# A change to a kernel

A Trainium2 kernel in raw Bass. Each change is traced through the code before it is run; then its result is given, and at the end why.

## The inputs

From the reference program:

~~~python
D_MODEL = 1024
BATCH = 1
SEQ = 256
DEPTH = 2
CHUNK = 64
Q_BLOCK = 128
RMS_EPS = 1e-6
FOX_HEADS = 4
FOX_HEAD_DIM = 64
DSA_HEADS = 4
DSA_HEAD_DIM = 64
DSA_KV_RANK = 128
IDX_HEADS = 8
IDX_HEAD_DIM = 32
IDX_TOPK = 256
RWKV_HEADS = 8
RWKV_HEAD_DIM = 64
RWKV_W_LORA = 64
RWKV_A_LORA = 64
RWKV_V_LORA = 32
RWKV_G_LORA = 128
RWKV_LN_EPS = 64e-5
FOX_W = FOX_HEADS * FOX_HEAD_DIM
DSA_W = DSA_HEADS * DSA_HEAD_DIM
RWKV_W = RWKV_HEADS * RWKV_HEAD_DIM
N_BRANCH = 3
GATE_W = N_BRANCH * D_MODEL
D_FF_DENSE = 2816
N_EXPERTS = 8
TOP_K_EXPERTS = 2
D_FF_EXPERT = 3584
FOX_COLS = (FOX_W, FOX_W, FOX_W, FOX_HEADS)
DSA_COLS = (DSA_W, DSA_KV_RANK, IDX_HEADS * IDX_HEAD_DIM, IDX_HEAD_DIM, IDX_HEADS)
RWKV_COLS = (RWKV_W, RWKV_W, RWKV_W, RWKV_W_LORA, RWKV_A_LORA, RWKV_G_LORA)
FOX_IN = sum(FOX_COLS)
DSA_IN = sum(DSA_COLS)
RWKV_IN = sum(RWKV_COLS)
D_IN = FOX_IN + DSA_IN + RWKV_IN + GATE_W
kernel_name = "hybrid_fox_dsa_rwkv7_moe_trunk"
~~~

The reference program's inputs, by name, type and shape:

~~~text
x: float32 [1, 256, 1024]
w_in: float32 [2, 1024, 6316]
b_gate: float32 [2, 3072]
g_mix: float32 [2, 1024]
fox_f_bias: float32 [2, 4]
dsa_kv_norm: float32 [2, 128]
dsa_w_uk: float32 [2, 4, 64, 128]
dsa_w_uv: float32 [2, 4, 128, 64]
rwkv_mu: float32 [2, 1792]
rwkv_w0: float32 [2, 512]
rwkv_w_up: float32 [2, 64, 512]
rwkv_a0: float32 [2, 512]
rwkv_a_up: float32 [2, 64, 512]
rwkv_g_up: float32 [2, 128, 512]
rwkv_k_k: float32 [2, 512]
rwkv_k_a: float32 [2, 512]
rwkv_r_k: float32 [2, 8, 64]
rwkv_ln_g: float32 [2, 512]
rwkv_ln_b: float32 [2, 512]
vres_down: float32 [1, 1024, 32]
vres_mu: float32 [1, 32]
vres_up: float32 [1, 32, 512]
vres_v0: float32 [1, 512]
p_fox: float32 [2, 256, 1024]
p_dsa: float32 [2, 256, 1024]
p_rwkv: float32 [2, 512, 1024]
w_out: float32 [2, 1024, 1024]
g_ffn: float32 [2, 1024]
ffn_w_gate: float32 [1, 1024, 2816]
ffn_w_up: float32 [1, 1024, 2816]
ffn_w_down: float32 [1, 2816, 1024]
router_w: float32 [1, 1024, 8]
router_b: float32 [1, 8]
moe_w_gate: float32 [1, 8, 1024, 3584]
moe_w_up: float32 [1, 8, 1024, 3584]
moe_w_down: float32 [1, 8, 3584, 1024]
g_final: float32 [1024]
~~~

## The kernel

This version passes the check below. Parts that the changes do not touch are left out, as marked.

~~~python
from contextlib import ExitStack
import concourse.bass as bass
from concourse import mybir
F32 = mybir.dt.float32
I32 = mybir.dt.int32
ALU = mybir.AluOpType
ACT = mybir.ActivationFunctionType
AX = mybir.AxisListType.X
P = 128
D = 1024
KD = D // P
T = 256
NT = T // P
DEPTH = 2
CHUNK = 64
EPS = 1e-6
FH, DH, RH, IH = 4, 4, 8, 8
HD = 64
TOPK = min(256, T // 4)
W_FOX = FH * HD
W_DSA = DH * HD
W_RW = RH * HD
KV = 128
FOX0 = 0
DSA0 = 3 * W_FOX + FH
RW0 = DSA0 + W_DSA + KV + IH * 32 + 32 + IH
GATE0 = RW0 + 3 * W_RW + 64 + 64 + 128
FF = 2816
NE = 8
FFE = 3584
NITEM = 16
LN_EPS = 64e-5
DECAY = 0.6065306597126334
NEG = -1e30
SLOT = KD * 512
CAP = 96
NG = CAP // 32
HALVES = ((0, 512), (2048, 384))
NLOAD = 24
def trunk(nc, a, out):
    ctx = ExitStack()
    with ctx:
        base = (nc.sbuf_base + 63) // 64 * 64
        end = nc.sbuf_usable_end
        cursor = [base]
        def place(name, shape, at=None, dt=F32):
            n = 4
            for s in shape[1:]:
                n *= s
            if at is None:
                at = cursor[0]
                cursor[0] = (at + n + 31) // 32 * 32
            assert at + n <= end, (name, at + n, end)
            return nc.alloc_sbuf_tensor_at(name, shape, dt, offset=at)
        def overlay(at, limit, items):
            made = {}
            for name, shape in items:
                n = 4
                for s in shape[1:]:
                    n *= s
                made[name] = place(name, shape, at)
                at += (n + 31) // 32 * 32
                assert at <= limit, (name, at, limit)
            return made
        ident = place("ident", [P, P])
        ones = place("ones", [P, P])
        blk = place("blk", [P, P])
# ... lines 68 to 73 left out
        pidx = place("pidx", [P, 1])
        cst = place("cst", [P, 8])
        rs = place("rs", [P, T])
        VA = place("VA", [P, P])
        VB = place("VB", [P, 64])
# ... lines 79 to 96 left out
        NS, NSE = 3, 8
# ... lines 98 to 157 left out
        E = overlay(moe0, end, [("ht", [P, NT, D]), ("xg", [P, KD, CAP]), ("Ys", [P, NG, 256]),
                                ("SpT", [P, NG, T]), ("Sl", [P, NT, CAP]), ("Sp", [P, NT, NG, 4, 32]),
                                ("lg", [P, NT, NE]), ("mr", [P, NT, NE]), ("sl", [P, NT, NE]),
                                ("eqr", [P, NT, NE]), ("csr", [P, NT, NE]), ("nr", [P, 4]),
# ... lines 162 to 170 left out
        F = overlay(lora0, lora1, [("gs", [P, NG, 512]), ("av", [P, NG, 512])])
        gs, av = F["gs"], F["av"]
        aT = place("aT", [P, NG, 4, P], sq0)
        banks = [ctx.enter_context(nc.psum_tensor(f"bank{i}", [P, 512], F32)) for i in range(8)]
        def sem(name):
            return ctx.enter_context(nc.semaphore(name))
        S = {n: sem(n) for n in (
# ... lines 178 to 191 left out
        def need(eng, name, value):
            assert value > 0
            eng.wait_ge(S[name], value)
        def stepper(eng, name):
            n = [0]
            def step(ins):
                ins.then_inc(S[name], 1)
                n[0] += 1
            def sync():
                if n[0]:
                    eng.wait_ge(S[name], n[0])
            return step, sync
# ... lines 204 to 206 left out
        def open_bank(pe, name):
            b = turn[0] % 8
            turn[0] += 1
            if fills[b]:
                pe.wait_ge(bank_done[b], fills[b])
            fills[b] += 1
            filling[name] = (b, fills[b])
            return banks[b]
        def close_bank(ins, name):
            ins.then_inc(bank_full[filling[name][0]], 1)
        def take(eng, name):
            b, n = filling[name]
            eng.wait_ge(bank_full[b], n)
            return banks[b]
        def done(ins, name):
            ins.then_inc(bank_done[filling[name][0]], 1)
        def need_sb(eng, name):
            b, n = filling[name]
            eng.wait_ge(bank_done[b], n)
# ... lines 226 to 228 left out
        def open_slot(pe, name):
            s = sturn[0] % NS
            sturn[0] += 1
            loads[s] += 1
            load_at[name] = (s, loads[s])
            pe.wait_ge(slot_full[s], 16 * loads[s])
            return slots[s]
        released = {}
        def free_slot(name, bank_name):
            b, n = filling[bank_name]
            released[name] = (bank_full[b], n)
        w_in = a["w_in"]
        def c3(t, k, n):
            return t[:, 0:k * n].rearrange("p (k n) -> p k n", k=k)
        def v2(bank):
            return bank[:, :].rearrange("p (m t) -> p m t", m=2)
        def v4(bank):
            return bank[:, :].rearrange("p (m t) -> p m t", m=4)
        block = ctx.enter_context(nc.Block())
        DOWN0 = FF // 512 + 1
        GI = 2
        DI = FF // 512
        loop_fill = {}
        @block.tensor
        def _(pe):
# ... lines 254 to 269 left out
            def norm(n):
                b = open_bank(pe, f"ss{n}")
                need(pe, "sq_ready", n + 1)
                for k in range(KD):
                    ins = mm(b[:, 0:T], ones[:, :], sq[:, k, :], start=k == 0, stop=k == KD - 1)
                close_bank(ins, f"ss{n}")
                need(pe, "h_ready", KD * (n + 1))
            def unit(o, w, c, n, rhs=h, nk=KD):
                for k in range(nk):
                    ins = mm(o, w[:, k, c:c + n], rhs[:, k, :], start=k == 0, stop=k == nk - 1)
                return ins
            def pair(name, w, c, wide=P):
                b = v2(open_bank(pe, name))
                unit(b[:, 0, :], w, c, P)
                ins = unit(b[:, 1, :], w, c + P, P)
                close_bank(ins, name)
                return ins
            def tokens(o, w, c, n):
                for tt in range(NT):
                    for k in range(KD):
                        ins = mm(o[:, tt, 0:n], h[:, k, tt * P:(tt + 1) * P], w[:, k, c:c + n],
                                 start=k == 0, stop=k == KD - 1)
                return ins
# ... lines 293 to 306 left out
            for l in range(DEPTH):
                L = f"{l}"
# ... lines 309 to 610 left out
                for nm, src, nk, ready in (("pf", oF, 2, 1), ("pd", oD, 2, 2), ("pr", yT, 4, 3)):
                    if nm == "pf":
# ... lines 613 to 615 left out
                        off = 0
                    elif nm == "pd":
                        need_sb(pe, L + "do")
                        off = 2
                    else:
                        w = c3(open_slot(pe, L + "pb"), 4, D)
                        need(pe, "o_ready", l + 1)
# ... lines 623 to 632 left out
                    if nm != "pf":
                        free_slot(L + ("pa" if nm == "pd" else "pb"), f"{l}{nm}3")
                need(pe, "merged", 4 * (l + 1))
                for s in range(2):
# ... lines 637 to 644 left out
                if l == 0:
# ... lines 646 to 650 left out
                    def dense(i, nf, first, last):
# ... lines 652 to 667 left out
                        for m in range(KD):
                            for k in range(nf):
                                ins = mm(v2(banks[4 + m // 2])[:, m % 2, :], w[:, k, m * P:(m + 1) * P],
                                         hid[:, k, :], start=first and k == 0, stop=last and k == nf - 1,
                                         skip_group_check=True)
                        ins.then_inc(S["down_done"], 1)
                    for bi in range(4, 8):
                        mm(banks[bi][:, :], cst[:, 0:1].broadcast_to([P, P]), cst[:, 0:1].broadcast_to([P, 512]),
                           start=True, stop=False, skip_group_check=True).then_inc(bank_full[bi], 1)
                    with pe.Fori(0, DI) as i:
# ... lines 678 to 687 left out
            br = b[:, 0:2 * NE].rearrange("p (t e) -> p t e", t=2)
            for tt in range(NT):
                for k in range(KD):
                    mm(br[:, tt, :], h[:, k, tt * P:(tt + 1) * P], w_rt[:, k, :], start=k == 0, stop=False)
                ins = mm(br[:, tt, :], ones[0:1, :], b_rt[:, :], start=False, stop=True)
            close_bank(ins, "rt")
            for tt in range(NT):
                for g in range(2):
                    n = f"ht{tt}{g}"
                    b = v4(open_bank(pe, n))
                    for j in range(4):
                        k = 4 * g + j
                        ins = nc.tensor.transpose(b[:, j, :], h[:, k, tt * P:(tt + 1) * P], ident[:, :])
                    close_bank(ins, n)
            need(pe, "route_c", 1)
# ... lines 703 to 707 left out
            close_bank(mm(b[:, 2 * NE:3 * NE], ones[:, :], sl[:, 1, :], start=False, stop=True), "cn")
            need(pe, "route_t", 1)
            b = open_bank(pe, "it")
            mm(b[:, 0:NITEM], ecol[:, 0:1].broadcast_to([P, P]), ident[:, 0:NITEM], start=True, stop=True)
            close_bank(mm(b[:, NITEM:2 * NITEM], ecol[:, 1:2].broadcast_to([P, P]), ident[:, 0:NITEM],
                          start=True, stop=True), "it")
            for i in range(4):
                need_sb(pe, f"ht{i // 2}{i % 2}")
            while turn[0] % 8:
                turn[0] += 1
            loop_fill["e"] = (list(fills), list(loads))
            for bi in range(8):
                pe.wait_ge(bank_done[bi], fills[bi])
            pe.wait_ge(S["tab_ready"], 2)
            items = pe.value_load(tab[0:1, NITEM:NITEM + 1], min_val=1, max_val=NITEM - 1)
            def gather():
                for half in range(2):
                    b = banks[half]
                    for j in range(4):
                        m = 4 * half + j
                        for tt in range(NT):
                            ins = mm(b[:, j * CAP:(j + 1) * CAP], ht[:, tt, m * P:(m + 1) * P], Sl[:, tt, :],
                                     start=tt == 0, stop=tt == NT - 1)
                    ins.then_inc(S["xg_full"], 1)
            pe.wait_ge(S["sel_item"], 1)
            gather()
            with pe.Fori(0, items) as i:
                def slot(n):
                    si, r = n % NSE, n // NSE
                    pe.wait_ge(slot_full[si], i * 48 + 16 * (loads[si] + r + 1))
                    return slots[si]
                def project(full, n0, width, b0, free):
                    for q in range(4):
                        w = c3(slot(n0 + q), 2, 4 * width)
                        for g in range(NG):
                            if q == 0 and free is not None:
                                free(g)
                            for kk in range(2):
                                k = 2 * q + kk
                                for p in range(4):
                                    ins = mm(banks[b0 + g][32 * p:32 * p + 32, 0:width], xg[:, k, 32 * g:32 * g + 32],
                                             w[:, kk, p * width:(p + 1) * width], start=k == 0, stop=k == KD - 1)
                            if q == 3 and g < NG - 1:
                                ins.then_inc(S[full], 1)
                        ins.then_inc(S["slots_used"], 1)
                def turned(half):
                    nb_ = HALVES[half][1] // P
                    for g in range(NG):
                        pe.wait_ge(S["av_done"], i * 6 + (3 + 3 * half + g + 1))
                        for b in range(nb_):
                            ins = nc.tensor.transpose(banks[3 + g][:, b * P:(b + 1) * P], av[:, g, b * P:(b + 1) * P],
                                                      ident[:, :])
                        ins.then_inc(S["t_full"], 1)
                def down(half, n0, q):
                    nb_ = HALVES[half][1] // P
                    w = c3(slot(n0 + q), nb_, D)
                    for g in range(NG):
                        if q == 0:
                            pe.wait_ge(S["aT_done"], i * 6 + (3 * half + g + 1))
                        o = banks[7][:, 0:256] if g == 2 else banks[6][:, 256 * g:256 * g + 256]
                        for b in range(nb_):
                            for p in range(4):
                                ins = mm(o[32 * p:32 * p + 32, :], aT[:, g, b, 32 * q:32 * q + 32],
                                         w[:, b, 256 * p:256 * p + 256],
                                         start=half == 0 and q == 0 and b == 0 and g != 1,
                                         stop=half == 1 and q == 3 and b == nb_ - 1, skip_group_check=True)
                        if half == 1 and q == 3 and g == 1:
                            ins.then_inc(S["d_full"], 1)
                    ins.then_inc(S["slots_used"], 1)
                def gate_bank(g):
                    if g == 0:
                        pe.wait_ge(S["xg_done"], i * 2 + 2)
                    elif g == 2:
                        pe.wait_ge(S["x_done"], i * 4 + 1)
                def up_bank(g):
                    pe.wait_ge(S["x_done"], i * 4 + (g + 2))
                def gate_bank_again(g):
                    pe.wait_ge(S["gs_done"], i * 6 + (g + 1))
                project("gate_full", 0, 512, 0, gate_bank)
                project("up_full", 4, 512, 3, up_bank)
                project("gate_full", 8, 384, 0, gate_bank_again)
                turned(0)
                for q in range(4):
                    down(0, 12, q)
                project("up_full", 16, 384, 3, None)
                turned(1)
                for q in range(4):
                    down(1, 20, q)
                    if q == 0:
                        pe.wait_ge(S["sel_item"], i + 2)
                        gather()
                        for g in range(NG):
                            o = banks[3][:, 0:256] if g == 2 else banks[2][:, 256 * g:256 * g + 256]
                            for tt in range(NT):
                                ins = nc.tensor.transpose(o[:, tt * P:(tt + 1) * P],
                                                          Sp[:, tt, g, :, :].rearrange("p r c -> p (r c)"), ident[:, :])
                            if g:
                                ins.then_inc(S["spt_full"], 1)
                pe.wait_ge(S["spt_done"], i * 2 + 2)
                pe.wait_ge(S["ys_act"], i + 1)
                pe.wait_ge(S["ys_dve"], i + 1)
                for j in range(2):
                    for g in range(NG):
                        for p in range(4):
                            ins = mm(v2(banks[2 + p])[:, j, :], Ys[32 * p:32 * p + 32, g, j * P:(j + 1) * P],
                                     SpT[32 * p:32 * p + 32, g, :], start=g == 0, stop=g == NG - 1)
                            if j == 1 and g == NG - 1:
                                ins.then_inc(S["s_full"], 1)
            n = 2 * DEPTH
            need(pe, "sq_ready", n + 1)
            for k in range(KD):
                ins = mm(banks[7][:, 0:T], ones[:, :], sq[:, k, :], start=k == 0, stop=k == KD - 1)
            ins.then_inc(S["y_item"], 1)
            need(pe, "h_ready", KD * (n + 1))
            for tt in range(NT):
                for g in range(2):
                    b = v4(banks[2 * tt + g])
                    for j in range(4):
                        k = 4 * g + j
                        ins = nc.tensor.transpose(b[:, j, :], h[:, k, tt * P:(tt + 1) * P], ident[:, :])
                    ins.then_inc(S["yscat"], 1)
        @block.sync
        def _(sp):
            def vec(tile, row, ap):
                n = ap.shape[0]
                sp.dma_start(rows[row:row + n, tile, :], ap).then_inc(S["rows_in"], 16)
            def lk(ap):
                return ap.rearrange("l (k p) -> (l k) p", p=P)
            sp.dma_start(xt[:, :, :], a["x"][0].rearrange("(t p) d -> p t d", p=P)).then_inc(S["x_in"], 16)
            vec(0, 0, lk(a["g_mix"]))
            vec(0, 16, lk(a["g_ffn"]))
            vec(0, 32, a["g_final"].rearrange("(k p) -> k p", p=P))
# ... lines 840 to 850 left out
            sp.dma_start(b_rt[:, :], a["router_b"]).then_inc(S["rows_in"], 16)
            def load(name, width, views):
                s, n = load_at[name]
                if (s, n - 1) in before:
                    sm, v = before[(s, n - 1)]
                    sp.wait_ge(sm, v)
                for i, (dst, src) in enumerate(views(slots[s])):
                    assert i == 0
                    sp.dma_start(dst, src).then_inc(slot_full[s], 16)
            before = {load_at[n]: released[n] for n in released}
            def columns(l, c0, n):
                src = w_in[l].rearrange("(k p) n -> p k n", p=P)[:, :, c0:c0 + n]
                return lambda t: [(c3(t, KD, n), src)]
# ... lines 864 to 878 left out
            for l in range(DEPTH):
                L = f"{l}"
# ... lines 881 to 908 left out
                def branch(parts):
                    def views(t):
                        return parts(t)
                    return views
# ... lines 913 to 954 left out
            md = a["moe_w_down"][0].rearrange("e (k p) n -> e p k n", p=P)
            def expert(e, free):
                n = 0
                for t_, half in ((mg, 0), (mu, 0), (mg, 1), (md, 0), (mu, 1), (md, 1)):
                    c0, width = HALVES[half]
                    nb_ = width // P
                    for q in range(4):
                        if t_ is md:
                            r0 = c0 // P + nb_ * q
                            src = t_[bass.ds(e, 1), :, r0:r0 + nb_, :]
                            dst = c3(slots[n % NSE], nb_, D)
                        else:
                            src = t_[bass.ds(e, 1), :, 2 * q:2 * q + 2, c0:c0 + 4 * width]
                            dst = c3(slots[n % NSE], 2, 4 * width)
                        free(n)
                        sp.dma_start(dst, src.rearrange("o p k n -> (o p) k n")).then_inc(slot_full[n % NSE], 16)
                        n += 1
            def first_free(n):
                if n >= NSE:
                    sp.wait_ge(S["slots_used"], n - NSE + 1)
# ... lines 975 to 977 left out
            with sp.Fori(0, rest) as i:
                e = sp.value_load(tab[0:1, bass.ds(i + 1, 1)], min_val=0, max_val=NE - 1)
                def free(n):
                    sp.wait_ge(S["slots_used"], i * NLOAD + (NLOAD + n - NSE + 1))
                expert(e, free)
            sp.wait_ge(S["out_tok"], 4)
            sp.dma_start(out[0].rearrange("(t p) d -> p t d", p=P), xt[:, :, :]).then_inc(S["stored"], 16)
            sp.wait_ge(S["stored"], 16)
        @block.gpsimd
        def _(gp):
            count, sync = stepper(gp, "pool_step")
            def step(ins):
                count(ins)
                sync()
            sel = nc.gpsimd.affine_select
            nc.gpsimd.memset(fbias[:, :], 0.0).then_inc(S["fb_zero"], 1)
            step(nc.gpsimd.memset(ident[:, :], 0.0))
            step(nc.gpsimd.memset(ones[:, :], 1.0))
            step(nc.gpsimd.memset(blk[:, :], 0.0))
            step(nc.gpsimd.memset(upper[:, :, :], 1.0))
            step(nc.gpsimd.memset(level[:, :, :], 0.0))
            step(nc.gpsimd.memset(fmask[:, :, :], 0.0))
            step(nc.gpsimd.memset(dmask[:, :, :], 0.0))
            step(nc.gpsimd.memset(cst[:, 0:1], 0.0))
            step(nc.gpsimd.memset(cst[:, 1:2], EPS))
            step(nc.gpsimd.memset(cst[:, 2:3], 1e-12))
            step(nc.gpsimd.memset(cst[:, 3:4], LN_EPS))
            step(nc.gpsimd.memset(cst[:, 4:5], 1.0))
            step(nc.gpsimd.iota(iota_i[:, :], pattern=[[1, P]], base=0, channel_multiplier=0))
            step(nc.gpsimd.iota(pidx_i[:, :], pattern=[[0, 1]], base=0, channel_multiplier=1))
            sync()
            step(nc.gpsimd.tensor_copy(iota[:, :], iota_i[:, :]))
            step(nc.gpsimd.tensor_copy(pidx[:, :], pidx_i[:, :]))
            step(nc.gpsimd.memset(blk[0:64, 0:64], 1.0))
            step(nc.gpsimd.memset(blk[64:128, 64:128], 1.0))
            step(nc.gpsimd.memset(dmask[0:64, 0, 64:128], NEG))
            step(nc.gpsimd.memset(dmask[0:64, 1, 192:256], NEG))
            for lv in range(7):
                bs = 1 << lv
                step(nc.gpsimd.memset(level[:, lv, :].rearrange("p (n b) -> p n b", b=2 * bs)[:, :, bs:], 1.0))
            step(sel(out=ident[:, :], in_=ident[:, :], compare_op=ALU.not_equal, fill=1.0, base=0,
                     pattern=[[-1, P]], channel_multiplier=1))
            for q in range(4):
                step(sel(out=upper[:, q, :], in_=upper[:, q, :], compare_op=ALU.is_ge if q % 2 else ALU.is_gt,
                         fill=0.0, base=0, pattern=[[1, P]], channel_multiplier=-1))
            for qt in range(NT):
# ... lines 1024 to 1038 left out
            sync()
            nc.gpsimd.memset(cst[:, 5:6], 0.0).then_inc(S["consts"], 1)
            for l in range(DEPTH):
                s_, n_ = load_at[f"{l}w1"]
                gp.wait_ge(slot_full[s_], 16 * n_)
                src = c3(slots[s_], KD, 260)[:, :, 256:260]
                if l:
                    need(gp, "merged", 4 * l)
                step(nc.gpsimd.memset(wf[:, :, :], 0.0))
                step(nc.gpsimd.tensor_copy(wf[:, :, 0:4], src))
                nc.gpsimd.tensor_copy(wf[:, :, 64:68], src).then_inc(S["f_w"], 1)
                s_, n_ = load_at[f"{l}w3"]
                gp.wait_ge(slot_full[s_], 16 * n_)
                src = c3(slots[s_], KD, 296)[:, :, 256:288]
                for q in range(4):
                    ins = nc.gpsimd.tensor_copy(wrep[:, :, 32 * q:32 * q + 32], src)
                    if q < 3:
                        step(ins)
                ins.then_inc(S["ik_w"], 1)
                need(gp, "ar_ready", l + 1)
                need_sb(gp, f"{l}vt1")
                need_sb(gp, f"{l}bo1")
                for lev in range(7):
                    for g in range(4):
                        if lev == 0:
                            for m in range(4 * g, 4 * g + 4):
                                need_sb(gp, f"{l}B{m}")
                        elif lev == 1:
                            need_sb(gp, f"{l}x0{g}")
                        else:
                            take(gp, f"{l}x{lev - 1}{g}")
                        nc.gpsimd.tensor_tensor(Lo[:, 4 * g:4 * g + 4, :], Bm[:, 4 * g:4 * g + 4, 0, :],
                                                level[:, lev:lev + 1, :].broadcast_to([P, 4, P]),
                                                ALU.mult).then_inc(S["lo_ready"], 1)
        @block.scalar
        def _(act):
            A = nc.scalar.activation
            step, sync = stepper(act, "scalar_step")
            need(act, "consts", 1)
            need(act, "smallw_in", 16 * 13)
            def copy(o, i, scale=1.0):
                return A(o, i, ACT.Copy, scale=scale)
            def evac(name, o, sel=lambda b: b[:, :], scale=1.0):
                b = take(act, name)
                done(copy(o, sel(b), scale), name)
            def norm_sq(n):
                need(act, "x_ready", n + 1)
                A(sq[:, :, :], x[:, :, :], ACT.Square, scale=1 / 32).then_inc(S["sq_ready"], 1)
            def norm_std(n):
                b = take(act, f"ss{n}")
                done(A(rs[:, :], b[:, 0:T], ACT.Sqrt, bias=cst[:, 1:2]), f"ss{n}")
            def exps(n, l):
                for part, buf in enumerate((L0, L1b)):
                    need(act, "max_ready", 2 * n + part + 1)
                    for hh in range(4):
                        A(buf[:, hh, :], buf[:, hh, :], ACT.Exp, bias=st[:, 2 * (n % 2) + part, 1, hh:hh + 1],
                          scale=0.125, accum_out=st[:, 2 * (n % 2) + part, 2, hh:hh + 1]
                          ).then_inc(S["exp_ready"], 1)
            for l in range(DEPTH):
                L = f"{l}"
# ... lines 1099 to 1116 left out
                need(act, "fox_e", l + 1)
                A(ft[:, :], ft[:, :], ACT.Ln, bias=cst[:, 4:5]).then_inc(S["fox_l"], 1)
                for i in range(8):
                    n = f"{l}rel{i // 4}{i % 4}"
# ... lines 1121 to 1125 left out
                b = take(act, L + "css")
                done(A(crin[:, :], b[:, 0:T], ACT.Sqrt, bias=cst[:, 1:2]), L + "css")
                evac(L + "ql0", ql[:, 0:4:2, :], v2)
                evac(L + "ql1", ql[:, 1:4:2, :], v2)
# ... lines 1130 to 1168 left out
                for g in range(2):
                    b = take(act, f"{l}ks{g}")
                    done(A(kstd[:, 2 * g:2 * g + 2, :], v2(b), ACT.Sqrt, bias=cst[:, 2:3]), f"{l}ks{g}")
                evac(f"{l}vt0", vt[:, 0, :])
                evac(f"{l}vt1", vt[:, 1, :])
# ... lines 1174 to 1193 left out
                for g in range(2):
                    b = take(act, f"{l}gv{g}")
                    done(A(ysq[:, 2 * g:2 * g + 2, :], v2(b), ACT.Sqrt, bias=cst[:, 3:4]), f"{l}gv{g}")
                fl, _, _ = loop_fill[f"g{l}"]
                with act.Fori(0, GI) as i:
# ... lines 1199 to 1210 left out
                    def silu(i, nf):
                        for g in range(nf // 2):
                            act.wait_ge(bank_full[g], i + (fl[g] + 1))
                            act.wait_ge(bank_done[2 + g], i + fl[2 + g])
                            A(hsig[:, 2 * g:2 * g + 2, :], v2(banks[g]), ACT.Silu).then_inc(bank_done[g], 1)
# ... lines 1216 to 1227 left out
            with act.Fori(0, items) as i:
                def silu(half):
                    width = HALVES[half][1]
                    for g in range(NG):
                        if g < NG - 1:
                            act.wait_ge(S["gate_full"], i * 4 + (2 * half + g + 1))
                        else:
                            act.wait_ge(S["slots_used"], i * NLOAD + (4, 12)[half])
                        act.wait_ge(S["av_done"], i * 6 + (3 * half + g + 1))
                        A(gs[:, g, 0:width], banks[g][:, 0:width], ACT.Silu).then_inc(S["gs_done"], 1)
                def turned(half):
                    width = HALVES[half][1]
                    for g in range(NG):
                        act.wait_ge(S["t_full"], i * 6 + (3 * half + g + 1))
                        A(aT[:, g, 0:width // P, :], banks[3 + g][:, 0:width].rearrange("p (b c) -> p b c", c=P),
                          ACT.Copy).then_inc(S["aT_done"], 1)
# ... lines 1244 to 1246 left out
                turned(1)
                act.wait_ge(S["spt_full"], i * 2 + 1)
                A(SpT[:, 0:2, :], v2(banks[2]), ACT.Copy).then_inc(S["spt_done"], 1)
                act.wait_ge(S["spt_full"], i * 2 + 2)
                A(SpT[:, 2, :], banks[3][:, 0:256], ACT.Copy).then_inc(S["spt_done"], 1)
                act.wait_ge(S["d_full"], i + 1)
                A(Ys[:, 0:2, :], v2(banks[6]), ACT.Copy).then_inc(S["ys_act"], 1)
            n = 2 * DEPTH
            need(act, "x_final", 1)
            A(sq[:, :, :], x[:, :, :], ACT.Square, scale=1 / 32).then_inc(S["sq_ready"], 1)
            need(act, "y_item", 1)
            A(rs[:, :], banks[7][:, 0:T], ACT.Sqrt, bias=cst[:, 1:2]).then_inc(S["fin_ready"], 1)
            for tt in range(NT):
                need(act, "yscat", 2 * tt + 1)
                A(xt[:, tt, 0:512], banks[2 * tt][:, :], ACT.Copy).then_inc(S["out_tok"], 1)
        @block.vector
        def _(dve):
            V = nc.vector
            tt_ = V.tensor_tensor
            step, sync = stepper(dve, "vector_step")
            def col(t, c):
                return t[:, c:c + 1]
# ... lines 1269 to 1280 left out
            need(dve, "smallw_in", 16 * 13)
            V.memset(cst[:, 6:7], 0.0).then_inc(S["x_ready"], 1)
            def norm(n, g0):
                need_sb(dve, f"ss{n}")
                step(V.reciprocal(rs[:, :], rs[:, :]))
                sync()
                for k in range(KD):
                    V.scalar_tensor_tensor(out=h[:, k, :], in0=x[:, k, :], scalar=col(VA, g0 + k), in1=rs[:, :],
                                           op0=ALU.mult, op1=ALU.mult).then_inc(S["h_ready"], 1)
            def scores(l, nm, n, mask):
                for part, (buf, nk) in enumerate(((L0, P), (L1b, T))):
# ... lines 1292 to 1300 left out
                    sync()
                    V.tensor_scalar(s_[:, 1, :], s_[:, 0, :], -0.125, None, ALU.mult).then_inc(S["max_ready"], 1)
                for part, (buf, nk) in enumerate(((L0, P), (L1b, T))):
                    s_ = st[:, 2 * (n % 2) + part]
# ... lines 1305 to 1309 left out
            for l in range(DEPTH):
                L = f"{l}"
# ... lines 1312 to 1322 left out
                step(V.tensor_scalar(nF8[:, :], F8[:, :], -8.0, None, ALU.mult))
                V.tensor_scalar(F8[:, :], F8[:, :], 8.0, None, ALU.mult).then_inc(S["fox_F"], 1)
                need_sb(dve, L + "iw")
                for i in range(8):
# ... lines 1327 to 1390 left out
                scores(l, "d", 2 * l + 1, wk)
                def shift(t0, t1, last=None):
                    step(tt_(mx[:, t0:t1, :], raw[:, t0:t1, 0:T], raw[:, t0:t1, 1:], ALU.subtract))
                    sync()
                    for t in range(t0, t1):
                        ins = V.scalar_tensor_tensor(out=mx[:, t, :], in0=mx[:, t, :], scalar=col(VA, 42 + 14 * l + t),
                                                     in1=raw[:, t, 1:], op0=ALU.mult, op1=ALU.add)
                        if last and t == t1 - 1:
                            ins.then_inc(S[last], 1)
                        else:
                            step(ins)
# ... lines 1402 to 1410 left out
                else:
                    V.memset(cst[:, 7:8], 0.0).then_inc(S["shift_ready"], 1)
                need_sb(dve, L + "v1")
                shift(4, 8)
# ... lines 1415 to 1421 left out
                if l == 0:
                    step(V.tensor_copy(vf[:, :, :], mx[:, 8:12, :]))
                    V.memset(cst[:, 7:8], 0.0).then_inc(S["v_ready"], 1)
                else:
                    need_sb(dve, L + "zv0")
# ... lines 1427 to 1469 left out
                def hc(t):
                    return t.rearrange("p j (c t) -> p j c t", c=2)
# ... lines 1472 to 1534 left out
                for i, nm in enumerate(("pf", "pd", "pr")):
# ... lines 1536 to 1543 left out
                    if i:
                        for g in range(4):
# ... lines 1546 to 1550 left out
                            if i == 1:
                                step(ins)
                            else:
                                ins.then_inc(S["merged"], 1)
                        if i == 1:
# ... lines 1556 to 1560 left out
                for g in range(4):
                    need_sb(dve, f"{l}xo{g}")
                V.memset(cst[:, 6:7], 0.0).then_inc(S["x_ready"], 1)
                norm(2 * l + 1, 16 + 8 * l)
                if l == 0:
                    fl, _, _ = loop_fill["d"]
                    def hidden(i, nf):
                        for g in range(nf // 2):
                            dve.wait_ge(bank_full[2 + g], i + (fl[2 + g] + 1))
                            dve.wait_ge(bank_done[g], i + (fl[g] + 1))
                            tt_(hid[:, 2 * g:2 * g + 2, :], hsig[:, 2 * g:2 * g + 2, :], v2(banks[2 + g]),
                                ALU.mult).then_inc(bank_done[2 + g], 1)
# ... lines 1573 to 1579 left out
                    for g in range(4):
                        dve.wait_ge(bank_done[4 + g], fl[4 + g] + 1)
                    V.memset(cst[:, 6:7], 0.0).then_inc(S["x_ready"], 1)
            b = take(dve, "rt")
            done(V.tensor_copy(lg[:, :, :], b[:, 0:2 * NE].rearrange("p (t e) -> p t e", t=2)), "rt")
# ... lines 1585 to 1587 left out
            sync()
            V.tensor_scalar(nr[:, 0:2], mr[:, :, 0], -1.0, None, ALU.mult).then_inc(S["route"], 1)
            for t in range(NT):
                step(V.tensor_scalar(sl[:, t, :], lg[:, t, :], mr[:, t, 1:2], None, ALU.is_gt))
                step(V.tensor_scalar(eqr[:, t, :], lg[:, t, :], mr[:, t, 1:2], None, ALU.is_equal))
            sync()
            step(V.tensor_reduce(out=nr[:, 2:4], in_=sl[:, :, :], op=ALU.add, axis=AX))
# ... lines 1595 to 1615 left out
            step(tt_(pos[:, :, :], pv, sl[:, :, :], ALU.mult))
            step(V.tensor_scalar(nb[:, 0, :], b[:, 2 * NE:3 * NE], 0.5, None, ALU.is_gt))
            step(V.tensor_scalar(cmp[:, :], b[:, 2 * NE:3 * NE], 2 * CAP + 0.5, None, ALU.is_gt))
            done(V.tensor_scalar(nb[:, 1, :], b[:, 2 * NE:3 * NE], CAP + 0.5, None, ALU.is_gt), "cn")
            need_sb(dve, "cn")
            sync()
            step(V.tensor_scalar(pos[:, :, :], pos[:, :, :], 1.0, None, ALU.subtract))
            step(tt_(nb[:, 0, :], nb[:, 0, :], nb[:, 1, :], ALU.add))
            sync()
            step(tt_(nb[:, 0, :], nb[:, 0, :], cmp[:, :], ALU.add))
            sync()
            step(V.tensor_scalar(nb[:, 0, 0:1], nb[:, 0, 0:1], 1.0, None, ALU.max))
            sync()
            step(V.tensor_tensor_scan(cb[:, :], nb[:, 0, :], nb[:, 0, :], 0.0, ALU.add, ALU.max))
            sync()
            step(V.tensor_scalar(cmp[:, :], cb[:, :], pidx[:, 0:1], None, ALU.is_le))
            step(V.tensor_scalar(more[:, :], cb[0:1, NE - 1:NE], 1.0, None, ALU.subtract))
            step(V.tensor_copy(tab[0:1, NITEM:NITEM + 1], cb[0:1, NE - 1:NE]))
            sync()
# ... lines 1635 to 1641 left out
            sync()
            V.tensor_scalar(ecol[:, 1:2], ecol[:, 1:2], float(CAP), None, ALU.mult).then_inc(S["route_t"], 1)
            b = take(dve, "it")
            done(V.tensor_copy(ebc[:, :, :], b[:, 0:2 * NITEM].rearrange("p (a i) -> p a i", a=2)), "it")
            need_sb(dve, "it")
            V.tensor_copy(tab[0:1, 0:NITEM], ebc[0:1, 0, :]).then_inc(S["tab_ready"], 1)
            step(tt_(oh[:, :, :], ebc[:, 0, :].unsqueeze(2).broadcast_to([P, NITEM, NE]),
                     iota[:, 0:NE].unsqueeze(1).broadcast_to([P, NITEM, NE]), ALU.is_equal))
            sync()
            for src, dst in ((pos, posI), (gt, gateI)):
                for t in range(NT):
                    step(tt_(pr[:, :, :], oh[:, :, :], src[:, t, :].unsqueeze(1).broadcast_to([P, NITEM, NE]), ALU.mult))
                    sync()
                    step(V.tensor_reduce(out=dst[:, t, :], in_=pr[:, :, :], op=ALU.add, axis=AX))
                    sync()
            for t in range(NT):
                step(tt_(posI[:, t, :], posI[:, t, :], ebc[:, 1, :], ALU.subtract))
            sync()
            dve.wait_ge(S["tab_ready"], 2)
            items = dve.value_load(tab[0:1, NITEM:NITEM + 1], min_val=1, max_val=NITEM - 1)
            def pick(i):
                for t in range(NT):
                    ins = V.tensor_scalar(Sl[:, t, :], iota[:, 0:CAP], posI[:, t, bass.ds(i, 1)], None, ALU.is_equal)
                return ins
            V.memset(cst[:, 6:7], 0.0).then_inc(S["av_done"], 3)
            V.memset(cst[:, 7:8], 0.0).then_inc(S["x_done"], 4)
            pick(0).then_inc(S["sel_item"], 1)
            for half in range(2):
                dve.wait_ge(S["xg_full"], half + 1)
                V.tensor_copy(xg[:, 4 * half:4 * half + 4, :],
                              banks[half][:, 0:4 * CAP].rearrange("p (k c) -> p k c", c=CAP)).then_inc(S["xg_done"], 1)
            slots4 = iota[:, 0:CAP].rearrange("p (g c) -> p g c", c=32).unsqueeze(2).broadcast_to([P, NG, 4, 32])
            with dve.Fori(0, items) as i:
                def act_up(half):
                    width = HALVES[half][1]
                    for g in range(NG):
                        if g < NG - 1:
                            dve.wait_ge(S["up_full"], i * 4 + (2 * half + g + 1))
                        else:
                            dve.wait_ge(S["slots_used"], i * NLOAD + (8, 20)[half])
                        dve.wait_ge(S["gs_done"], i * 6 + (3 * half + g + 1))
                        tt_(av[:, g, 0:width], gs[:, g, 0:width], banks[3 + g][:, 0:width],
                            ALU.mult).then_inc(S["av_done"], 1)
                pick(i + 1)
                for t in range(NT):
                    ins = V.tensor_scalar(Sp[:, t, :, :, :], slots4, posI[:, t, bass.ds(i, 1)],
                                          gateI[:, t, bass.ds(i, 1)], ALU.is_equal, ALU.mult)
                ins.then_inc(S["sel_item"], 1)
                act_up(0)
                act_up(1)
                for half in range(2):
                    dve.wait_ge(S["xg_full"], i * 2 + (half + 3))
                    V.tensor_copy(xg[:, 4 * half:4 * half + 4, :],
                                  banks[half][:, 0:4 * CAP].rearrange("p (k c) -> p k c", c=CAP)).then_inc(S["xg_done"], 1)
                dve.wait_ge(S["slots_used"], i * NLOAD + NLOAD)
                V.tensor_copy(Ys[:, 2, :], banks[7][:, 0:256]).then_inc(S["ys_dve"], 1)
                for p in range(4):
                    dve.wait_ge(S["s_full"], i * 4 + (p + 1))
                    o = x[:, 2 * p:2 * p + 2, :]
                    tt_(o, o, v2(banks[2 + p]), ALU.add).then_inc(S["x_done"], 1)
            dve.wait_ge(S["x_done"], items * 4 + 4)
            V.memset(cst[:, 6:7], 0.0).then_inc(S["x_final"], 1)
            need(dve, "fin_ready", 1)
            step(V.reciprocal(rs[:, :], rs[:, :]))
            sync()
            for k in range(KD):
                V.scalar_tensor_tensor(out=h[:, k, :], in0=x[:, k, :], scalar=col(VA, 32 + k), in1=rs[:, :],
                                       op0=ALU.mult, op1=ALU.mult).then_inc(S["h_ready"], 1)
            for t in range(NT):
                need(dve, "yscat", 2 * t + 2)
                V.tensor_copy(xt[:, t, 512:1024], banks[2 * t + 1][:, :]).then_inc(S["out_tok"], 1)
_INS = ["x", "w_in", "b_gate", "g_mix", "fox_f_bias", "dsa_kv_norm", "dsa_w_uk", "dsa_w_uv", "rwkv_mu",
        "rwkv_w0", "rwkv_w_up", "rwkv_a0", "rwkv_a_up", "rwkv_g_up", "rwkv_k_k", "rwkv_k_a", "rwkv_r_k",
        "rwkv_ln_g", "rwkv_ln_b", "vres_down", "vres_mu", "vres_up", "vres_v0", "p_fox", "p_dsa",
        "p_rwkv", "w_out", "g_ffn", "ffn_w_gate", "ffn_w_up", "ffn_w_down", "router_w", "router_b",
        "moe_w_gate", "moe_w_up", "moe_w_down", "g_final"]
def kernel(**inputs):
    import numpy as _np
    import concourse.bacc as _bacc
    from concourse import mybir as _mybir
    from concourse.bass_utils import run_bass_kernel_spmd as _run
    nc = _bacc.Bacc("TRN2", target_bir_lowering=False, num_devices=1)
    arrays, aps = {}, {}
    for name in _INS:
        v = _np.ascontiguousarray(inputs[name])
        arrays[f"in_{name}"] = v
        aps[name] = nc.dram_tensor(f"in_{name}", v.shape, _mybir.dt.from_np(v.dtype), kind="ExternalInput").ap()
    o = nc.dram_tensor("out_0", (1, T, D), F32, kind="ExternalOutput").ap()
# ... lines 1730 to 1733 left out
~~~

## The check

Each version is built for the chip and then run in the instruction-level simulator with its race detector on. The run must end, and the outputs must be finite and agree with the reference within bounds. A version can fail by a data race, a semaphore race, a deadlock, NaN or inf, wrong values, a read of memory that it has not written, or a refusal by the build. The simulator fills memory that was never written with NaN and refuses most reads of bytes that still belong to an earlier tile.

## Change 1, to the kernel above

~~~diff
--- before.py
+++ after.py
@@ -37,6 +37,7 @@
 NG = CAP // 32
 HALVES = ((0, 512), (2048, 384))
 NLOAD = 24
+SCAT = (3, 4, 5, 7)
 def trunk(nc, a, out):
     ctx = ExitStack()
     with ctx:
@@ -729,6 +730,14 @@
                             ins = mm(b[:, j * CAP:(j + 1) * CAP], ht[:, tt, m * P:(m + 1) * P], Sl[:, tt, :],
                                      start=tt == 0, stop=tt == NT - 1)
                     ins.then_inc(S["xg_full"], 1)
+            def scatter():
+                for j in range(2):
+                    for g in range(NG):
+                        for p in range(4):
+                            ins = mm(v2(banks[SCAT[p]])[:, j, :], Ys[32 * p:32 * p + 32, g, j * P:(j + 1) * P],
+                                     SpT[32 * p:32 * p + 32, g, :], start=g == 0, stop=g == NG - 1)
+                            if j == 1 and g == NG - 1:
+                                ins.then_inc(S["s_full"], 1)
             pe.wait_ge(S["sel_item"], 1)
             gather()
             with pe.Fori(0, items) as i:
@@ -736,8 +745,15 @@
                     si, r = n % NSE, n // NSE
                     pe.wait_ge(slot_full[si], i * 48 + 16 * (loads[si] + r + 1))
                     return slots[si]
-                def project(full, n0, width, b0, free):
+                def scatter_add():
+                    pe.wait_ge(S["spt_done"], i * 2 + 2)
+                    pe.wait_ge(S["ys_act"], i + 1)
+                    pe.wait_ge(S["ys_dve"], i + 1)
+                    scatter()
+                def project(full, n0, width, b0, free, between=None):
                     for q in range(4):
+                        if q == 2 and between is not None:
+                            between()
                         w = c3(slot(n0 + q), 2, 4 * width)
                         for g in range(NG):
                             if q == 0 and free is not None:
@@ -764,6 +780,8 @@
                     for g in range(NG):
                         if q == 0:
                             pe.wait_ge(S["aT_done"], i * 6 + (3 * half + g + 1))
+                            if half == 0 and g == 2:
+                                pe.wait_ge(S["x_done"], i * 4 + 4)
                         o = banks[7][:, 0:256] if g == 2 else banks[6][:, 256 * g:256 * g + 256]
                         for b in range(nb_):
                             for p in range(4):
@@ -776,14 +794,16 @@
                     ins.then_inc(S["slots_used"], 1)
                 def gate_bank(g):
                     if g == 0:
+                        pe.wait_ge(S["xg_done"], i * 2 + 1)
+                    elif g == 1:
                         pe.wait_ge(S["xg_done"], i * 2 + 2)
-                    elif g == 2:
-                        pe.wait_ge(S["x_done"], i * 4 + 1)
+                    else:
+                        pe.wait_ge(S["spt_done"], i * 2 + 1)
                 def up_bank(g):
-                    pe.wait_ge(S["x_done"], i * 4 + (g + 2))
+                    pe.wait_ge(S["x_done"], i * 4 + (g + 1))
                 def gate_bank_again(g):
                     pe.wait_ge(S["gs_done"], i * 6 + (g + 1))
-                project("gate_full", 0, 512, 0, gate_bank)
+                project("gate_full", 0, 512, 0, gate_bank, scatter_add)
                 project("up_full", 4, 512, 3, up_bank)
                 project("gate_full", 8, 384, 0, gate_bank_again)
                 turned(0)
@@ -793,26 +813,19 @@
                 turned(1)
                 for q in range(4):
                     down(1, 20, q)
-                    if q == 0:
-                        pe.wait_ge(S["sel_item"], i + 2)
-                        gather()
-                        for g in range(NG):
-                            o = banks[3][:, 0:256] if g == 2 else banks[2][:, 256 * g:256 * g + 256]
-                            for tt in range(NT):
-                                ins = nc.tensor.transpose(o[:, tt * P:(tt + 1) * P],
-                                                          Sp[:, tt, g, :, :].rearrange("p r c -> p (r c)"), ident[:, :])
-                            if g:
-                                ins.then_inc(S["spt_full"], 1)
-                pe.wait_ge(S["spt_done"], i * 2 + 2)
-                pe.wait_ge(S["ys_act"], i + 1)
-                pe.wait_ge(S["ys_dve"], i + 1)
-                for j in range(2):
-                    for g in range(NG):
-                        for p in range(4):
-                            ins = mm(v2(banks[2 + p])[:, j, :], Ys[32 * p:32 * p + 32, g, j * P:(j + 1) * P],
-                                     SpT[32 * p:32 * p + 32, g, :], start=g == 0, stop=g == NG - 1)
-                            if j == 1 and g == NG - 1:
-                                ins.then_inc(S["s_full"], 1)
+                for g in range(NG):
+                    o = banks[3][:, 0:256] if g == 2 else banks[2][:, 256 * g:256 * g + 256]
+                    for tt in range(NT):
+                        ins = nc.tensor.transpose(o[:, tt * P:(tt + 1) * P],
+                                                  Sp[:, tt, g, :, :].rearrange("p r c -> p (r c)"), ident[:, :])
+                    if g:
+                        ins.then_inc(S["spt_full"], 1)
+                pe.wait_ge(S["sel_item"], i + 2)
+                gather()
+            pe.wait_ge(S["spt_done"], items * 2 + 2)
+            pe.wait_ge(S["ys_act"], items + 1)
+            pe.wait_ge(S["ys_dve"], items + 1)
+            scatter()
             n = 2 * DEPTH
             need(pe, "sq_ready", n + 1)
             for k in range(KD):
@@ -1070,6 +1083,10 @@
                         nc.gpsimd.tensor_tensor(Lo[:, 4 * g:4 * g + 4, :], Bm[:, 4 * g:4 * g + 4, 0, :],
                                                 level[:, lev:lev + 1, :].broadcast_to([P, 4, P]),
                                                 ALU.mult).then_inc(S["lo_ready"], 1)
+            need(gp, "x_ready", 4)
+            nc.gpsimd.memset(Ys[:, :, :], 0.0).then_inc(S["ys_act"], 1)
+            nc.gpsimd.memset(SpT[:, :, :], 0.0).then_inc(S["spt_done"], 2)
+            nc.gpsimd.memset(cst[:, 0:1], 0.0).then_inc(S["ys_dve"], 1)
         @block.scalar
         def _(act):
             A = nc.scalar.activation
@@ -1664,13 +1681,17 @@
                     ins = V.tensor_scalar(Sl[:, t, :], iota[:, 0:CAP], posI[:, t, bass.ds(i, 1)], None, ALU.is_equal)
                 return ins
             V.memset(cst[:, 6:7], 0.0).then_inc(S["av_done"], 3)
-            V.memset(cst[:, 7:8], 0.0).then_inc(S["x_done"], 4)
             pick(0).then_inc(S["sel_item"], 1)
             for half in range(2):
                 dve.wait_ge(S["xg_full"], half + 1)
                 V.tensor_copy(xg[:, 4 * half:4 * half + 4, :],
                               banks[half][:, 0:4 * CAP].rearrange("p (k c) -> p k c", c=CAP)).then_inc(S["xg_done"], 1)
             slots4 = iota[:, 0:CAP].rearrange("p (g c) -> p g c", c=32).unsqueeze(2).broadcast_to([P, NG, 4, 32])
+            def add_item(i):
+                for p in range(4):
+                    dve.wait_ge(S["s_full"], i * 4 + (p + 1))
+                    o = x[:, 2 * p:2 * p + 2, :]
+                    tt_(o, o, v2(banks[SCAT[p]]), ALU.add).then_inc(S["x_done"], 1)
             with dve.Fori(0, items) as i:
                 def act_up(half):
                     width = HALVES[half][1]
@@ -1682,6 +1703,7 @@
                         dve.wait_ge(S["gs_done"], i * 6 + (3 * half + g + 1))
                         tt_(av[:, g, 0:width], gs[:, g, 0:width], banks[3 + g][:, 0:width],
                             ALU.mult).then_inc(S["av_done"], 1)
+                add_item(i)
                 pick(i + 1)
                 for t in range(NT):
                     ins = V.tensor_scalar(Sp[:, t, :, :, :], slots4, posI[:, t, bass.ds(i, 1)],
@@ -1695,10 +1717,7 @@
                                   banks[half][:, 0:4 * CAP].rearrange("p (k c) -> p k c", c=CAP)).then_inc(S["xg_done"], 1)
                 dve.wait_ge(S["slots_used"], i * NLOAD + NLOAD)
                 V.tensor_copy(Ys[:, 2, :], banks[7][:, 0:256]).then_inc(S["ys_dve"], 1)
-                for p in range(4):
-                    dve.wait_ge(S["s_full"], i * 4 + (p + 1))
-                    o = x[:, 2 * p:2 * p + 2, :]
-                    tt_(o, o, v2(banks[2 + p]), ALU.add).then_inc(S["x_done"], 1)
+            add_item(items)
             dve.wait_ge(S["x_done"], items * 4 + 4)
             V.memset(cst[:, 6:7], 0.0).then_inc(S["x_final"], 1)
             need(dve, "fin_ready", 1)
~~~

### Trace

1. Hunks in diff order.
- `SCAT = (3, 4, 5, 7)`: four scatter banks, formerly 2 to 5.
- `scatter()`: the old scatter loop on the SCAT banks, incrementing `s_full` four times per call.
- `scatter_add()` and `between`: scatter moves into the first gate projection, before q = 2, with waits on `spt_done`, `ys_act` and `ys_dve`.
- `down`: new wait `x_done >= 4i+4` before bank 7.
- `gate_bank` and `up_bank`: altered waits on `xg_done`, `spt_done` and `x_done`.
- End of the PE body: the Sp transposes now precede `sel_item` and `gather`; one scatter follows the loop.
- GpSimd: memsets of `Ys`, `SpT` and `cst[:, 0:1]`, incrementing `ys_act` 1, `spt_done` 2, `ys_dve` 1.
- DVE: the `x_done` seed of 4 is gone; `add_item(i)` opens the body and `add_item(items)` follows the loop.

2. Counts of `spt_done`. GpSimd gives 2, and ACT adds 2 per item, so the total after item i-1 is 2i+2. The first of that pair is 2i+1, the copy of bank 2. `gate_bank(2)` waits 2i+1, exactly the release of bank 2. At i=0 it waits 1, i=1 waits 3, and i=items-1 waits 2·items-1. `scatter_add` waits 2, 4, and so on; the tail waits `items * 2 + 2`. These match.

3. Counts of `ys_act` and `ys_dve`. Each starts at 1 and gains 1 per item, so i+1 stands for item i-1's result. The tail waits items+1. `ys_act` is on the memset covering all of `Ys`, so the `ys_dve` increment on a `cst` memset need not protect any `Ys` bytes.

4. Can different increments meet one wait? On item 0, ACT raises `spt_done` only after `spt_full`, which PE issues after its wait for 2. ACT raises `ys_act` after `d_full`, later in PE order than its wait for 1. DVE raises `ys_dve` after `slots_used >= 24`, again after PE passed 1. Each GpSimd increment is therefore ordered before the other engine's first one.

5. Count of `x_done`. Without the seed, `add_item(i)` takes it from 4i to 4i+4. `up_bank(g)` waits 4i+g+1, and adds p=0,1,2 read banks 3,4,5, which are exactly up banks 3+g. Bank 7 is p=3, guarded by `if half == 0 and g == 2` with 4i+4. At the end there are items+1 calls, total 4·items+4, which is the value DVE waits for. `s_full` likewise reaches 4i+4 per scatter and 4·items+4 at the tail.

6. Are the SCAT banks free when scatter writes? Bank 3 last held the Sp transpose for g=2, read by ACT under the second `spt_done`, which is waited. Banks 4 and 5 last held `turned(1)` transposes; `down(1, 20, 0)` waited for `aT_done` of every g. Bank 7 was read by the `Ys[:, 2, :]` copy, covered by `ys_dve`. Bank 6 is read by ACT under `ys_act`, waited before any later `down`. On item 0 all eight were released by the `bank_done` waits. The final norm's bank 7 write follows `sq_ready`, after `x_final`, after the last add.

7. Open accumulation groups. The gate groups in banks 0 to 2 are half done when scatter runs. The Trainium skill (PSUM page) says `first_mm` clears bits only in its own bank and written quadrants; the SCAT tuple shares no bank with 0 to 2. Within scatter each row tile p has its own bank, so different row tiles do not write one bank together, and j=0 completes before j=1 starts in each bank.

8. Gate operands. Bank 0 now waits only `xg_done >= 2i+1`. At q=0, g=0 the matmuls read `xg[:, 0:2]`, written by half 0's copy of k 0 to 3, and that copy also freed bank 0. g=1 waits 2i+2 before touching bank 1, and the q=2 reads of k=4,5 come later. DVE may still read bank 1 while PE writes bank 0, a different bank.

9. The sharpest question: the transposes read `Sp` before `pe.wait_ge(S["sel_item"], i + 2)`. Is the read ordered? DVE writes `Sp`, then runs `act_up(0)` and `act_up(1)`. After those, `av_done` is 3+6(i+1) = 6i+9. PE waited for 6i+9 in `turned(1)` at g=2. The Trainium skill (tensor engine page) calls VectorE's queue strict FIFO, and that increment is on the sixth product after the write. So `Sp` is written. That same wait implies `sel_item` already reached i+2, making the later wait redundant.

10. Banks at the item's end. Transposes to bank 2 follow ACT's half 1 silu, since `av_done` 6i+9 needed `gs_done` 6i+6. Bank 3 is covered by `aT_done` 6i+4. Gather's banks 0 and 1 are covered by the same silu chain.

11. Reuse of SBUF. The next item's `Sp` write follows DVE's `xg_full` waits; gather now follows the transposes on PE, so they are finished. `Sl` is overwritten by `pick(i + 1)` only after both `xg_full` of its last reader. `SpT` and `Ys` are rewritten after `spt_full`, `d_full` or `slots_used`, all later in PE order than scatter. The add to `x` in item i+1 follows the one in item i through PE: `x_done` 4i+4 is waited, then `s_full` rises.

12. Could the loop stall? In item i DVE blocks first on `s_full`. PE needs for it slots n=0 and 1, `xg_done` 2i+2, and item i-1's `spt_done`, `ys_act`, `ys_dve`. All come from work before DVE's block; ACT's tail needs only `spt_full` and `d_full`, already issued. SP runs eight slots ahead. PE's `x_done` waits come after scatter was issued. No cycle appears, and at the tail nothing follows that feeds back.

13. GpSimd memsets. `need(gp, "x_ready", 4)`: the printed increments are the start, layer 0's residual, the dense end and layer 1's residual, so 4 is after layer 1's mixer and `xo`. GpSimd may memset SBUF; no PSUM is named. `Ys` and `SpT` lie in the E overlay, whose earlier tenants are in omitted lines. Routing tiles of E are disjoint by `overlay`, and `x`, `h` and the loop's slots live beside `Ys` later. Mixer buffers should be dead by then, though those lines are not printed. The PE readers of `cst[:, 0:1]` belong to layer 0, before `x_ready` 3; ACT biases use other columns.

14. Values. Item 0's scatter multiplies zeros by zeros and adds 0 to `x`; item i's scatter adds item i-1; the tail adds the last. Every item is added once, and `x_final` follows.

15. Weighing. Nothing found fails. The riskiest new access is the `Sp` read ahead of its `sel_item` wait, closed by `pe.wait_ge(S["av_done"], i * 6 + (3 + 3 * half + g + 1))`. The residual doubt is what the early memsets overlie. The forecast is a pass.

Verdict before the run: it passes the check (chance of passing: 86 in 100).

### Result

The version passed the check. It also gave the right result on a Trainium2 chip.

## Why change 1 passed

A near version failed with a data race:

~~~text
PsumBankConflict: PSUM bank conflict (core 0): DVE READ(bank1) and the earlier PE WRITE(bank1) both use PSUM bank 1, partitions 0-31, and nothing orders them: the earlier instruction is PE instruction #2866 and engine DVE is only synchronized with PE instructions through #2857.
Prior Instruction I-3314 :  PE Matmult out=[dt.float32@bank1_set:[[512, 32], [1, 512]]] in=[dt.float32@slot0_77_set:[[4096, 128], [1, 512]], dt.float32@xg_159_set+32:[[768, 128], [1, 32]]] start_tensor_calc=True stop_tensor_calc=False tile_size=(128, 32) tile_position=(0, 0) 
[cut]
~~~

From that version to this one:

~~~diff
--- before.py
+++ after.py
@@ -754,5 +754,4 @@
                     for q in range(4):
                         if q == 2 and between is not None:
-                            pe.wait_ge(S["xg_done"], i * 2 + 2)
                             between()
                         w = c3(slot(n0 + q), 2, 4 * width)
@@ -797,5 +796,7 @@
                     if g == 0:
                         pe.wait_ge(S["xg_done"], i * 2 + 1)
-                    elif g == 2:
+                    elif g == 1:
+                        pe.wait_ge(S["xg_done"], i * 2 + 2)
+                    else:
                         pe.wait_ge(S["spt_done"], i * 2 + 1)
                 def up_bank(g):
~~~

The easiest place to break was the first gate projection's use of bank 1. Before item i, at the end of item i-1 or ahead of the loop, `gather()` leaves `xg` data in banks 0 and 1, and DVE empties them half by half, raising `xg_done` to 2i+1 and then 2i+2. The change lets the projection start at 2i+1, when only bank 0 is known to be read. What keeps bank 1 right is `elif g == 1:` with `pe.wait_ge(S["xg_done"], i * 2 + 2)`, met at q = 0 before the first matmul into `banks[1]`. It also covers the `xg` chunks 4 to 7 read from q = 2 on.

The near version had that wait only at q == 2, before `between()`. That covered the chunks, not the bank. Its message names a PE write of bank 1, `tile_position=(0, 0)`, stationary operand `xg_159_set+32` with 32 columns: k = 0, g = 1, p = 0, the first matmul of g = 1. The DVE read of bank 1 is the half 1 copy, ordered only through PE #2857, while the write is #2866. The rule comes from the message and the Trainium skill's PSUM page: two engines on one bank and quadrant must be ordered. The kernel before the change waited for 2i+2 already at g = 0.

The trace in hindsight. The forecast was right. Step 8 decided it: g=1 waits 2i+2 before bank 1, and the later chunks follow. Step 11's clause on the add to `x` also holds: item i+1's `s_full` rises in `scatter()` before that item's `up_bank`, and PE's last `x_done` wait before it, in item i's `down`, is for 4i+4, which covers the adds of item i. Step 13 rested on left-out lines for what `Ys` and `SpT` overlie; the pass settles that doubt for this run. Step 9's order of the `Sp` read was also accepted.

To carry over. When one wait for a whole hand-over is split so that work starts after its first half, check separately the operand chunks and the PSUM banks that the second half still holds, and place its wait before the first use of either.
